# A change to a kernel

A Trainium2 kernel in raw Bass. Each change is traced through the code before it is run; then its result is given, and at the end why.

## The inputs

From the reference program:

~~~python
D_MODEL = 1024
BATCH = 1
SEQ = 256
DEPTH = 2
N_MIXERS = 2
N_SSM_LAYERS = (DEPTH + 1) // 2
N_ATTN_LAYERS = DEPTH // 2
SSM_WIDTH = D_MODEL
SSM_GROUP = 16
SSM_GROUPS = SSM_WIDTH // SSM_GROUP
SSM_STATE = 64
DT_MIN = 1e-3
DT_MAX = 1e-1
HEAD_DIM = 128
N_HEADS = D_MODEL // HEAD_DIM
ATTN_WIDTH = N_HEADS * HEAD_DIM
ROT_DIM = HEAD_DIM // 4
ROPE_THETA = 500000.0
MOBA_BLOCK = 256
MOBA_TOPK = 3
Q_CHUNK = 128
NORM_EPS = 1e-6
MLA_HEADS = 8
MLA_NOPE = 64
MLA_ROPE = 32
MLA_V = 64
MLA_Q_RANK = 256
MLA_KV_RANK = 128
Q_BLOCK = 128
CONV_CH = 512
CONV_WIDTH = 31
RET_HEADS = 4
RET_DK = 128
RET_DV = 256
RET_CHUNK = 128
FFN_HIDDEN = -(-8 * D_MODEL // (3 * 256)) * 256
N_BRANCH = 3
ROPE_BASE = 10000.0
EPS = 1e-6
IN_SPLITS = (MLA_Q_RANK, MLA_KV_RANK, MLA_ROPE, 2 * CONV_CH,
             RET_HEADS * RET_DK, RET_HEADS * RET_DK, RET_HEADS * RET_DV, RET_HEADS * RET_DV,
             N_BRANCH * D_MODEL)
_drawn_inputs = setup_inputs
def setup_inputs(seed=0):
    out = dict(first_inputs(seed))
    for name, value in second_inputs(seed + 1).items():
        if name != "x":
            out[name + "_2"] = value
    return out
def setup_inputs(seed=0):
    import zlib
    import numpy as np
    out = dict(_drawn_inputs(seed))
    spreads = {}
    factors = {'norm_g': 3.538,
     'ssm_a_re': 43.493,
     'ssm_b_glu': 8.0,
     'attn_q_gain': 8.0,
     'attn_k_gain': 8.0,
     'ln_ffn_post_2': 16.783,
     'mla_q_norm_2': 21.819,
     'mla_kv_norm_2': 8.0,
     'conv_ln_g_2': 22.512,
     'conv_ln_b_2': 23.856,
     'ret_gn_g_2': 27.552,
     'ln_mix_post_2': 8.0,
     'ln_ffn_pre_2': 3.658,
     'conv_b_dw_2': 8.0,
     'ret_decay_logits_2': 29.72}
    for name, (base, spread) in spreads.items():
        noise = np.random.default_rng([zlib.crc32(name.encode()), seed]).standard_normal(out[name].shape)
        drawn = base * np.exp(spread * noise) if base else spread * noise
        out[name] = __import__('jax').numpy.asarray(drawn.astype(out[name].dtype))
    for name, factor in factors.items():
        out[name] = (out[name] * factor).astype(out[name].dtype)
    return out
~~~

## The kernel

This version passes the check below. Parts that the changes do not touch are left out, as marked.

~~~python
import math
from contextlib import ExitStack
import numpy as np
import concourse.bass as bass
from concourse import mybir
F32 = mybir.dt.float32
F32R = mybir.dt.float32r
I32 = mybir.dt.int32
ALU = mybir.AluOpType
ACT = mybir.ActivationFunctionType
AX = mybir.AxisListType.X
P = 128
SEQ = 256
TT = SEQ // P
D = 1024
DT = D // P
EPS = 1e-6
GROUPS, GROUP, STATE = 64, 16, 64
SUB = 8
NSUB = SEQ // SUB
Q = GROUPS // 2
PARTS = 4
PQ = Q // PARTS
PCOLS = D // PARTS
JB = P // NSUB
GB = GROUPS // PARTS // JB
HEADS, HD = 8, 128
ROT = HD // 4
DEPTH2 = 2
MLA_H, NOPE, ROPE, MV = 8, 64, 32, 64
MQK = NOPE + ROPE
QR, KVR = 256, 128
CONV, TAPS = 512, 31
PAD = TAPS // 2
RH, RDK, RDV = 4, 128, 256
HID = 2816
HT = HID // P
FCH = 256
SIDE_TAPS = 10
R = 4
SLOT = 1024
def weight_plan():
    chunks = []
    def add(name, n, width, ktiles):
        slots = [(k, min(2, ktiles - k)) for k in range(0, ktiles, 2)]
        for i in range(n):
            chunks.append((f"{name}{i}", width, slots))
# ... lines 48 to 65 left out
    slot, off, table, slots = 0, 0, {}, []
    for c, (name, width, parts) in enumerate(chunks):
        table[name] = dict(index=c, width=width, first=slot, n=len(parts))
        for k, nk in parts:
# ... lines 70 to 73 left out
def rope_tables_host(dim, theta, n):
    half = dim // 2
    inv = (np.float32(theta) ** (-(np.arange(half, dtype=np.float32) * np.float32(2.0)) / np.float32(dim))).astype(np.float32)
    ang = np.arange(n, dtype=np.float32)[:, None] * inv[None, :]
    return np.cos(ang.astype(np.float64)).astype(np.float32), np.sin(ang.astype(np.float64)).astype(np.float32)
C_ID, C_MASK = 0, 128
C_COS1 = C_MASK + TT * SEQ
C_SIN1 = C_COS1 + TT * ROT // 2
C_DF = C_SIN1 + TT * ROT // 2
C_DB = C_DF + TT * SEQ
C_INVR = C_DB + TT * SEQ
C_INVM = C_INVR + RDK // 2
N_CONST = C_INVM + ROPE // 2
N_ANG = GROUPS // 2 + RDK + ROPE
NORMS = ["hn", "h1"] + [f"L{l}.{n}" for l in range(DEPTH2) for n in ("h", "h2")]
# ... lines 89 to 103 left out
TWO_PI = 2.0 * math.pi
PI_A = 6.28125
PI_B = float(np.float32(round((TWO_PI - PI_A) * 2.0 ** 21) / 2.0 ** 21))
PI_C = TWO_PI - PI_A - PI_B
ROUND = 12582912.0
PI_IN = 3.1415925
class Count:
    def __init__(self):
        self.n = 0
    def __call__(self):
        self.n += 1
        return 1
def build(nc, stream, consts, x_in, ssm_ab, ssm_ldt, ssm_bc, rows, qk_gain, positions, decay, conv_p, lat_gain, out):
    table, slots, _ = weight_plan()
    NS = len(slots)
    u_scr = nc.dram_tensor("u_scratch", [SEQ, D], F32, kind="Internal").ap()
    y_scr = nc.dram_tensor("y_scratch", [SEQ, D], F32, kind="Internal").ap()
    ctx = ExitStack()
    with ctx:
        def sb(name, shape, dt=F32, scope=None):
            return (scope or ctx).enter_context(nc.sbuf_tensor(name, shape, dt))
        def sem(name):
            return ctx.enter_context(nc.semaphore(name))
# ... lines 127 to 229 left out
        acc = [[ctx.enter_context(nc.psum_tensor(f"acc{p}{t}", [P, 512], F32)) for t in range(TT)] for p in range(2)]
        tp = [ctx.enter_context(nc.psum_tensor(f"turned{i}", [P, 512], F32)) for i in range(2)]
        mx = [ctx.enter_context(nc.psum_tensor(f"mixed{i}", [P, 512], F32)) for i in range(2)]
# ... lines 233 to 354 left out
        dve_steps = sem("dve_steps")
# ... lines 356 to 360 left out
        def stats_of(name, n):
            if name not in stat_cols:
                stat_cols[name] = (sum(k for _, k in stat_cols.values()), n)
            a = stat_cols[name][0]
            return stat[:, a:a + n]
        def split_name(name):
            layer = int(name[1]) if name[0] == "L" else 0
            kind = name.split(".", 1)[1] if name[0] == "L" else name
            base = kind.rstrip("0123456789")
            return layer, base, int(kind[len(base):])
        def reader_of(name, t):
            l, kind, i = split_name(name)
            n = 2 * i + t + 1
            return {
# ... lines 375 to 377 left out
                "ssm_out.": (x_updated, n), "attn_out.": (x_updated, 4 + n),
                "attn_in.": (squares_made, n) if i < 4 else (v_copied, n - 8) if i < 6 else (attn_z_silu, n - 12),
                "lat.": (lat_copied, 2 * l + t + 1),
                "uq.": (mla_q_copied, 4 * l + n), "ukv.": (mla_v_copied, 4 * l + n),
# ... lines 382 to 389 left out
        GAINS = [("norm0", rows_normed, 2), ("d_skip", gelu_made, 4), ("b_glu", glu_biased, 4),
# ... lines 391 to 397 left out
        def gain_row(eng, name):
            n = gain_no[name]
            eng.wait_ge(gain_in[n % 2], 16 * (n // 2 + 1))
            return gains[:, n % 2, :]
        def chunks_ending(a, b):
            return [(n, c["first"] + c["n"]) for n, c in table.items() if a < c["first"] + c["n"] <= b]
        def splitter(make):
            state = [0]
            def upto(n):
                while state[0] < min(n, NS):
                    make(state[0])
                    state[0] += 1
            return upto
        def banks_of(eng, name):
            c = table[name]
            eng.wait_ge(slot_used, c["first"] + c["n"])
            return [acc[c["index"] % 2][t][:, 0:c["width"]] for t in range(TT)]
        block = ctx.enter_context(nc.Block())
        @block.tensor
        def _(pe):
            pos = 0
            acc_user = [None, None]
            mix_user = [None, None]
            def f_tiles(chunk):
                if ".uq." in chunk:
                    return c_hi, c_lo, 0
                if ".ukv." in chunk:
                    return c_hi, c_lo, QR // P
                if ".down." in chunk:
                    return h2_hi, h2_lo, 0
                if ".conv_o." in chunk:
                    return cf_hi, cf_lo, 0
                return (f0_hi, f0_lo, 0) if chunk.startswith("ssm_in") else (f_hi, f_lo, 0)
            def run(n):
                nonlocal pos
                for _ in range(n):
                    s = slots[pos]
                    c = table[s["chunk"]]
                    par, w = c["index"] % 2, s["width"]
                    hi, lo, k0 = f_tiles(s["chunk"])
                    first, last = pos == c["first"], pos == c["first"] + c["n"] - 1
                    pe.wait_ge(lo_made, pos + 1)
                    for t in range(TT):
                        if first and acc_user[par]:
                            who, value = reader_of(acc_user[par], t)
                            pe.wait_ge(who, value)
                        for kk in range(s["nk"]):
                            k = k0 + s["k"] + kk
                            wh = w_hi[:, pos % R, kk * w:(kk + 1) * w]
                            wl = w_lo[:, pos % R, kk * w:(kk + 1) * w]
                            xh, xl = (f[:, k, t * P:(t + 1) * P] for f in (hi, lo))
                            o = acc[par][t][:, 0:w]
                            pe.matmul(o, xh, wh, start=first and kk == 0, stop=False)
                            pe.matmul(o, xl, wh, start=False, stop=False)
                            i = pe.matmul(o, xh, wl, start=False, stop=last and kk == s["nk"] - 1)
                    i.then_inc(slot_used, 1)
                    acc_user[par] = s["chunk"]
                    pos += 1
            def mix(name, who, value):
                n = len(mix_at)
                mix_at[name] = (n, pos)
                if mix_user[n % 2]:
                    pe.wait_ge(mix_user[n % 2][0], mix_user[n % 2][1])
                mix_user[n % 2] = (who, value)
                return mx[n % 2]
            def turn(name, ktiles, src, ready, feeds=False, late=None):
                start = len(turn_at)
                fed = start
                def feed(upto):
                    nonlocal fed
                    while fed < upto:
                        fed += 1
                        pe.wait_ge(turned_lo, fed)
                        run(1)
                for k in range(0, ktiles, 2):
                    if k == late:
                        feed(len(turn_at))
                    n = len(turn_at)
                    turn_at[f"{name}.{k // 2}"] = (n, pos)
                    if n >= 2:
                        pe.wait_ge(turned_lo, n - 1)
                    for t in range(TT):
                        who, value = ready(t, k)
                        pe.wait_ge(who, value)
                        for kk in range(min(2, ktiles - k)):
                            i = pe.transpose(tp[n % 2][:, kk * SEQ + t * P:kk * SEQ + (t + 1) * P], src(t, k + kk), ident)
                    i.then_inc(turned, 1)
                    if feeds:
                        feed(n - 1)
                if feeds:
                    feed(len(turn_at))
            def split_made():
                pe.wait_ge(turned_lo, len(turn_at))
            def tiles_of(tensor):
                return lambda t, k: tensor[:, t, k * P:(k + 1) * P]
            pe.wait_ge(consts_in, 16)
            turn("hn", DT, tiles_of(hT), lambda t, k: (rows_normed, t + 1), True)
            run(12)
            def taps_and_turned_b(qd):
                pe.wait_ge(b_mats_made, qd + 1)
# ... lines 498 to 505 left out
                def turned_b(n):
                    b = mix(f"ssm{qd}.bt{n}", b_T_copied, 4 * qd + n + 1)
                    for k in range(4):
                        c, q = divmod(4 * n + k, PQ)
                        i = pe.transpose(b[:, k * P:(k + 1) * P], bm[:, c, q, :], ident)
                    i.then_inc(mixed, 1)
# ... lines 512 to 536 left out
            def outputs(qd):
                pe.wait_ge(toeplitz_in, 16 * SUB * (qd + 1))
                for e in range(2):
                    if qd > 0:
                        pe.wait_ge(y_copied, 2 * qd - 1 + e)
                    for j in range(JB):
                        for g in range(e, GB, 2):
                            col = (GB * j + g) * GROUP
                            o = tp[e][32 * j:32 * j + 32, (g // 2) * P:(g // 2 + 1) * P]
                            pe.matmul(o, ug[:, qd % 2, g, j * NSUB:(j + 1) * NSUB], mm[:, qd % 2, :, col:col + GROUP],
                                      start=(g == e), stop=False, skip_group_check=True)
                pe.wait_ge(states_made, qd + 1)
                pe.wait_ge(c_mats_made, qd + 1)
                for q in range(PQ):
                    for c in range(2):
                        for e in range(2):
                            o = tp[e][32 * (q // 2):32 * (q // 2) + 32, (q % 2) * P:(q % 2 + 1) * P]
                            rowsel = slice(64 * e, 64 * e + 64)
                            i = pe.matmul(o, st[rowsel, qd % 2, c, q, :], cm[rowsel, qd % 2, c, q, :], start=False,
                                          stop=(c == 1), skip_group_check=True)
                            if q == PQ - 1 and c == 1:
                                i.then_inc(y_ready, 1)
            taps_and_turned_b(0)
# ... lines 560 to 573 left out
                def fill_gap():
                    nonlocal spare
                    n = min(per_gap, spare)
                    run(n)
                    spare -= n
# ... lines 579 to 612 left out
            pe.wait_ge(attn_qk_roped, 8)
            heads("attn", HEADS, HD, HD, lambda t, h: qT[:, t, h * HD:(h + 1) * HD],
                  lambda t, h: kT[:, t, h * HD:(h + 1) * HD], lambda t, h: vT[:, t, h * HD:(h + 1) * HD],
                  a_qk, a_p, a_pt, 0, True, lambda h: 2 * (h // 4) + 2, 13, 1)
            turn("attn_o", DT, tiles_of(hT), lambda t, k: (attn_rows, t + 1), True)
            run(4)
            for l in range(DEPTH2):
# ... lines 620 to 625 left out
                for n in range(2):
                    b = mix(f"L{l}.cin{n}", conv_in, 2 * l + n + 1)
                    for kk in range(2):
                        for t in range(TT):
                            k = 2 * n + kk
                            x = pe.transpose(b[:, kk * SEQ + t * P:kk * SEQ + (t + 1) * P], ga[:, t, k * P:(k + 1) * P], ident)
                    x.then_inc(mixed, 1)
# ... lines 633 to 700 left out
            def load_u(qd):
                sp.wait_ge(u_stored[qd // 2], 16 * TT)
                if qd > 1:
                    sp.wait_ge(u_ordered, qd - 1)
                for j in range(JB):
                    col = qd * PCOLS + j * GB * GROUP
                    sp.dma_start(uk[32 * j:32 * j + 32, qd % 2, :, :],
                                   u_scr[:, col:col + GB * GROUP].rearrange("(k m) d -> k m d", m=SUB)).then_inc(u_sub_in[qd % 2], 16)
            def toeplitz(qd):
                sp.wait_ge(taps_copied, qd + 1)
                sp.wait_ge(toeplitz_zero, 1)
                if qd > 1:
                    sp.wait_ge(y_ready, 2 * qd - 2)
                taps = kts[:, :, :, :].rearrange("p q e c -> p (q e c)")
                for s in range(SUB):
                    sp.dma_start(mm[0:GROUP * (s + 1), qd % 2, s, :], taps[GROUP * (SUB - 1 - s):P, :]).then_inc(toeplitz_in, 16)
            def y_to_rows(qd):
                sp.wait_ge(y_copied, 2 * qd + 2)
                for j in range(JB):
                    col = qd * PCOLS + j * GB * GROUP
                    sp.dma_start(y_scr[:, col:col + GB * GROUP].rearrange("(k l) d -> k l d", l=SUB),
                                 yk[32 * j:32 * j + 32, :, :]).then_inc(y_stored, 16)
                sp.wait_ge(y_stored, 16 * JB * (qd + 1))
                cols = slice(qd * PCOLS, (qd + 1) * PCOLS)
                for t in range(TT):
                    sp.dma_start(yT[:, t, cols], y_scr[t * P:(t + 1) * P, cols]).then_inc(y_in, 16)
# ... lines 727 to 756 left out
        def _(act):
            pos = 0
            def make_hi(s):
                n = slots[s]["nk"] * slots[s]["width"]
                act.wait_ge(raw_in[s % R], 16 * (s // R + 1))
                if s >= R:
                    act.wait_ge(slot_used, s - R + 1)
                act.activation(w_hi[:, s % R, 0:n], raw[:, s % R, 0:n], ACT.Copy).then_inc(hi_made, 1)
            splits = splitter(make_hi)
            def take(name):
                n, p = mix_at[name]
                splits(p + R - 1)
                act.wait_ge(mixed, n + 1)
                return mx[n % 2]
            def run(n):
                nonlocal pos
                for name, end in chunks_ending(pos, pos + n):
                    splits(end + R - 1)
                    evac(name)
                pos += n
            def turn_hi(name, dst, ktiles, scale=1.0, k0=0, begin=0):
                for k in range(begin, ktiles, 2):
                    n, p = turn_at[f"{name}.{k // 2}"]
                    splits(p + R - 1)
                    act.wait_ge(turned, n + 1)
                    nk = min(2, ktiles - k)
                    act.activation(dst[:, k0 + k:k0 + k + nk, :], tp[n % 2][:, 0:nk * SEQ].rearrange("p (k t) -> p k t", t=SEQ),
                                   ACT.Copy, scale=scale).then_inc(turned_hi, 1)
            last_squares = None
            def squares(src, total, done, value, scale=1.0):
                nonlocal last_squares
                if last_squares:
                    act.wait_ge(last_squares[0], last_squares[1])
                act.activation(junk[:, 0:src.shape[1]], src, ACT.Square, scale=scale, accum_out=total).then_inc(done, 1)
                last_squares = (done, value)
            def square_sums(name, ready, value, each=1):
                a = stats_of(name, 4)
                for t in range(TT):
                    act.wait_ge(ready, value + t * each)
                    squares(xT[:, t, :], a[:, t:t + 1], norm_sums, 2 * NORMS.index(name) + t + 1)
# ... lines 797 to 867 left out
            def pair_c(qd):
                if qd > 0:
                    act.wait_ge(mixed, mix_at[f"ssm{qd - 1}.taps"][0] + 1)
                for e in range(2):
                    rowsel = slice(64 * e, 64 * e + 64)
                    for c in range(2):
                        x = act.activation(cp2[rowsel, c, :, e, :], bc[rowsel, 2 + c, :, PQ * qd:PQ * (qd + 1)].rearrange("p c q -> p q c"), ACT.Copy)
                    x.then_inc(c_paired, 1)
# ... lines 876 to 878 left out
                def turned_b(n):
                    b = take(f"ssm{qd}.bt{n}")
                    act.activation(bt[:, n // 2, 4 * (n % 2):4 * (n % 2) + 4, :], b[:, :].rearrange("p (q c) -> p q c", c=P),
                                   ACT.Copy).then_inc(b_T_copied, 1)
# ... lines 883 to 891 left out
            def y_out(qd):
                for e in range(2):
                    act.wait_ge(y_ready, 2 * qd + e + 1)
                    b = tp[e]
                    if qd > 0:
                        act.wait_ge(y_stored, 16 * JB * qd)
                    for g in range(GB // 2):
                        col = (2 * g + e) * GROUP
                        x = act.activation(yk[:, :, col:col + GROUP], b[:, g * P:(g + 1) * P].rearrange("p (l c) -> p l c", c=GROUP), ACT.Copy)
                    x.then_inc(y_copied, 1)
            def gelu_tanh(qd):
                act.wait_ge(gelu_in, qd + 1)
                act.activation(gw[:, :, :], gw[:, :, :], ACT.Tanh, scale=math.sqrt(2.0 / math.pi)).then_inc(gelu_tanh_made, 1)
            def u_groups(qd):
                act.wait_ge(u_sub_in[qd % 2], 16 * JB * (qd // 2 + 1))
                if qd > 0:
                    act.wait_ge(mixed, mix_at[f"ssm{qd - 1}.u"][0] + 1)
                act.activation(uo[:, :, :, :], uk[:, qd % 2, :, :].rearrange("p m (g c) -> p g m c", c=GROUP), ACT.Copy).then_inc(u_ordered, 1)
                b = take(f"ssm{qd}.u")
                if qd > 1:
                    act.wait_ge(y_ready, 2 * qd - 2)
                act.activation(ug[:, qd % 2, :, :], b[:, :].rearrange("p (g k) -> p g k", k=P), ACT.Copy).then_inc(u_groups_copied, 1)
# ... lines 914 to 934 left out
            run(19)
            def heads(tag, n_heads, dk, qk, probs, probs_t, stt, base, masked, spare, per_gap):
                def gap():
                    nonlocal spare
                    n = min(per_gap, spare)
                    run(n)
                    spare -= n
                for i in range(n_heads + 1):
# ... lines 943 to 950 left out
                    if i < n_heads:
                        b = take(f"{tag}.s{i}")
                        act.wait_ge(max_found, base + i + 1)
                        for t in range(TT):
                            src, col, scale = ((a_s[:, i % 2, t, :], t, 1.0) if masked else
                                               (b[:, t * SEQ:(t + 1) * SEQ], 6 + t, MQK ** -0.5))
                            act.activation(probs[:, i % 2, t, :], src, ACT.Exp, bias=stt[:, i % 2, col:col + 1], scale=scale,
                                           accum_out=stt[:, i % 2, 2 + t:3 + t]).then_inc(probs_made, 1)
                    gap()
            act.wait_ge(decay_abs, 1)
# ... lines 961 to 1021 left out
        def _(dve):
            count = Count()
            pos = 0
            def make_lo(s):
                n = slots[s]["nk"] * slots[s]["width"]
                dve.wait_ge(hi_made, s + 1)
                if s >= R:
                    dve.wait_ge(slot_used, s - R + 1)
                dve.tensor_tensor(w_lo[:, s % R, 0:n], raw[:, s % R, 0:n], w_hi[:, s % R, 0:n].bitcast(F32),
                                  ALU.subtract).then_inc(lo_made, 1)
            splits = splitter(make_lo)
            def take(name):
                n, p = mix_at[name]
                splits(p + R - 1)
                dve.wait_ge(mixed, n + 1)
                return mx[n % 2]
            def run(n):
                nonlocal pos
                for name, end in chunks_ending(pos, pos + n):
                    splits(end + R - 1)
                    evac(name)
                pos += n
            def turn_lo(name, hi, lo, ktiles, scale=1.0, k0=0, begin=0):
                for k in range(begin, ktiles, 2):
                    n, p = turn_at[f"{name}.{k // 2}"]
                    splits(p + R - 1)
                    dve.wait_ge(turned_hi, n + 1)
                    nk = min(2, ktiles - k)
                    dve.scalar_tensor_tensor(out=lo[:, k0 + k:k0 + k + nk, :].rearrange("p k t -> p (k t)"),
                                             in0=tp[n % 2][:, 0:nk * SEQ], scalar=scale,
                                             in1=hi[:, k0 + k:k0 + k + nk, :].rearrange("p k t -> p (k t)").bitcast(F32),
                                             op0=ALU.mult, op1=ALU.subtract).then_inc(turned_lo, 1)
            def stt(o, a, s, b, op0=ALU.mult, op1=ALU.mult):
                return dve.scalar_tensor_tensor(out=o, in0=a, scalar=s, in1=b, op0=op0, op1=op1)
            def tt(o, a, b, op):
                return dve.tensor_tensor(o, a, b, op)
            def ts(o, a, s1_, s2_, op0, op1=None):
                return dve.tensor_scalar(o, a, s1_, s2_, op0, op1) if op1 else dve.tensor_scalar(o, a, s1_, s2_, op0)
            def cmul(o_r, o_i, a_r, a_i, b_r, b_i, w):
                tt(w[0], a_r, b_r, ALU.mult).then_inc(dve_steps, count())
                tt(w[1], a_i, b_i, ALU.mult).then_inc(dve_steps, count())
                tt(w[2], a_r, b_i, ALU.mult).then_inc(dve_steps, count())
                tt(w[3], a_i, b_r, ALU.mult).then_inc(dve_steps, count())
                dve.wait_ge(dve_steps, count.n)
                tt(o_r, w[0], w[1], ALU.subtract).then_inc(dve_steps, count())
                tt(o_i, w[2], w[3], ALU.add).then_inc(dve_steps, count())
                dve.wait_ge(dve_steps, count.n)
            def apply_norm(no, gain):
                g = gain_row(dve, gain)
                a = stats_of(NORMS[no], 4)
                for t in range(TT):
                    dve.wait_ge(norm_roots, 2 * no + t + 1)
                    stt(hT[:, t, :], xT[:, t, :], a[:, 2 + t:3 + t], g).then_inc(rows_normed, 1)
            def evac(name):
                l, kind, i = split_name(name)
# ... lines 1077 to 1092 left out
                for t, b in enumerate(banks_of(dve, name)):
                    read = who[t][0]
                    if kind == "ssm_in.":
                        dve.wait_ge(z_tanh, 2 * (i - 2) + t + 1)
                        stt(zT[:, t, odd], zT[:, t, odd], 1.0, b, ALU.add).then_inc(read, 1)
                    elif kind == "glu." and name[0] != "L":
                        g = gain_row(dve, "b_glu")
# ... lines 1100 to 1104 left out
                    elif kind == "attn_in.":
                        dve.wait_ge(attn_z_tanh, 2 * (i - 6) + t + 1)
                        stt(szT[:, t, odd], szT[:, t, odd], 1.0, b, ALU.add).then_inc(read, 1)
                    elif kind == "glu.":
                        dve.wait_ge(conv_tanh_made, 2 * l + t + 1)
                        stt(ga[:, t, :], gt[:, t, :], 1.0, ga[:, t, :], ALU.add).then_inc(conv_glu_rows, 1)
                    elif kind == "ret." and i < 2:
                        ret_rope(l, i, t, b, read)
                    elif kind == "ret.":
                        dve.wait_ge(ret_g_tanh, 4 * l + 2 * (i - 4) + t + 1)
                        stt(rg[:, t, odd], rg[:, t, odd], 1.0, b, ALU.add).then_inc(read, 1)
                    elif kind == "mla_o.":
                        stt(gat[:, 0, t, cols], gat[:, 0, t, cols], 1.0, b, ALU.add).then_inc(read, 1)
                    elif kind in ("conv_o.", "ret_o."):
                        n = 1 if kind == "conv_o." else 2
                        stt(gat[:, n, t, cols], gat[:, n, t, cols], 1.0, b, ALU.add).then_inc(read, 1)
                        dve.wait_ge(read, who[t][1])
                        x = tt(gat[:, 0, t, cols], gat[:, 0, t, cols], gat[:, n, t, cols], ALU.add)
# ... lines 1123 to 1130 left out
                    elif kind == "ffn.":
                        n = HT * l + 2 * i + t
                        dve.wait_ge(ffn_tanh, n + 1)
                        stt(ft[:, i % 2, t, :], ft[:, i % 2, t, :], 1.0, b[:, 0:FCH], ALU.add).then_inc(dve_steps, count())
                        dve.wait_ge(dve_steps, count.n)
                        tt(fh[:, i % 2, t, :], ft[:, i % 2, t, :], b[:, FCH:2 * FCH], ALU.mult).then_inc(read, 1)
                if kind == "glu." and name[0] != "L":
                    for t in range(TT):
                        dve.wait_ge(glu_tanh, 2 * i + t + 1)
                        stt(yT[:, t, cols], junk[:, 512 * t:512 * (t + 1)], 1.0, yT[:, t, cols], ALU.add).then_inc(glu_rows_half, 1)
                        dve.wait_ge(glu_rows_half, 2 * i + t + 1)
                        tt(yT[:, t, cols], yT[:, t, cols], zT[:, t, cols], ALU.mult).then_inc(glu_rows, 1)
# ... lines 1143 to 1166 left out
            for w, quarter in ((sin_w, 0.0), (cos_w, 0.25)):
# ... lines 1168 to 1170 left out
                dve.wait_ge(dve_steps, count.n)
                stt(w, turns_w, -PI_A, ang, ALU.mult, ALU.add).then_inc(dve_steps, count())
                dve.wait_ge(dve_steps, count.n)
                stt(w, turns_w, -PI_B, w, ALU.mult, ALU.add).then_inc(dve_steps, count())
                dve.wait_ge(dve_steps, count.n)
                stt(w, turns_w, -PI_C, w, ALU.mult, ALU.add).then_inc(dve_steps, count())
                dve.wait_ge(dve_steps, count.n)
                if quarter:
                    ts(w, w, math.pi / 2, None, ALU.add).then_inc(dve_steps, count())
                    dve.wait_ge(dve_steps, count.n)
                last = ts(w, w, PI_IN, -PI_IN, ALU.min, ALU.max)
                if not quarter:
                    last.then_inc(dve_steps, count())
            last.then_inc(angles, 1)
            dve.wait_ge(sines, 1)
            dve.wait_ge(ssm_mag, 1)
# ... lines 1187 to 1189 left out
            dve.tensor_copy(par[:, 3:5, :], both[:, :, 0:Q]).then_inc(dve_steps, count())
            splits(R + 2)
            dve.wait_ge(dve_steps, count.n)
            c_, sn_, mag = par[:, 3, :], par[:, 4, :], par[:, 2, :]
# ... lines 1194 to 1201 left out
            dve.tensor_copy(par[:, 12, :], par[:, 13, :]).then_inc(turn_base, 1)
            splits(R + 4)
            wide = gw[:, :, :].rearrange("p t n -> p (t n)").rearrange("p (a t q) -> p a t q", a=4, q=Q)
            cmul(pw[:, 0, 2, :], pw[:, 1, 2, :], pw[:, 0, 1, :], pw[:, 1, 1, :], pw[:, 0, 1, :], pw[:, 1, 1, :], w4)
            for k, n in ((2, 2), (4, 4)):
                by = [pw[:, c, k:k + 1, :].broadcast_to([P, n, Q]) for c in range(2)]
                cmul(pw[:, 0, k + 1:k + 1 + n, :], pw[:, 1, k + 1:k + 1 + n, :], *by,
                     pw[:, 0, 1:1 + n, :], pw[:, 1, 1:1 + n, :], [wide[:, a, 0:n, :] for a in range(4)])
            for m in range(SUB):
# ... lines 1211 to 1213 left out
                else:
                    x.then_inc(powers_made, 1)
            splits(R + 6)
            den, rden, nr, t1, t2 = (par[:, k, :] for k in (5, 6, 7, 8, 9))
            f_r, f_i = par[:, 10, :], par[:, 11, :]
# ... lines 1219 to 1226 left out
            for o, a, b, op in ((f_r, lr, li, ALU.add), (f_i, li, lr, ALU.subtract)):
# ... lines 1228 to 1233 left out
                dve.wait_ge(dve_steps, count.n)
            splits(R + 7)
            dve.wait_ge(ssm_mats_in, 16)
            fbb = [f.unsqueeze(1).broadcast_to([P, GROUP, Q]) for f in (f_r, f_i)]
            w = [x[:, n:n + 512].rearrange("p (c q) -> p c q", q=Q) for x in (junk, flat) for n in (0, 512)]
            tt(w[0], bc[:, 0, :, :], fbb[0], ALU.mult).then_inc(dve_steps, count())
# ... lines 1240 to 1248 left out
            def b_mats(qd):
# ... lines 1250 to 1252 left out
                tmp = junk[:, :].rearrange("p (q m c) -> p q m c", m=SUB, c=GROUP)
                pr, pi = (pwb[:, c, :, q0:q0 + PQ].rearrange("p m q -> p q m").unsqueeze(3).broadcast_to([P, PQ, SUB, GROUP]) for c in range(2))
                fr, fi = (bc[:, c, :, q0:q0 + PQ].rearrange("p c q -> p q c").unsqueeze(2).broadcast_to([P, PQ, SUB, GROUP]) for c in range(2))
                o = [bm[:, c, :, :].rearrange("p q (m c) -> p q m c", c=GROUP) for c in range(2)]
                for n, (x0, x1, op) in enumerate(((fr, fi, ALU.subtract), (fi, fr, ALU.add))):
# ... lines 1258 to 1298 left out
                n = NSUB - 1
                tt(st[:, qd % 2, 0, :, 1:], s0[:, :, 0:n], s2__[:, :, 0:n], ALU.subtract).then_inc(dve_steps, count())
                tt(st[:, qd % 2, 1, :, 1:], g0[:, :, 0:n], g1[:, :, 0:n], ALU.add).then_inc(states_made, 1)
            def gelu(qd):
                dve.wait_ge(y_in, 16 * TT * (qd + 1))
                g = gain_row(dve, "d_skip")
                cols = slice(qd * PCOLS, (qd + 1) * PCOLS)
                y, u, gg = yT[:, :, cols], uT[:, :, cols], gw[:, :, :]
                dve.wait_ge(states_made, min(qd + 2, PARTS))
                if qd > 0:
                    dve.wait_ge(gelu_made, qd)
                tt(gg, u, g[:, cols].unsqueeze(1).broadcast_to([P, TT, PCOLS]), ALU.mult).then_inc(dve_steps, count())
                dve.wait_ge(dve_steps, count.n)
                tt(y, y, gg, ALU.add).then_inc(dve_steps, count())
                dve.wait_ge(dve_steps, count.n)
                tt(gg, y, y, ALU.mult).then_inc(dve_steps, count())
                dve.wait_ge(dve_steps, count.n)
                ts(gg, gg, 0.044715, 1.0, ALU.mult, ALU.add).then_inc(dve_steps, count())
                dve.wait_ge(dve_steps, count.n)
                tt(gg, gg, y, ALU.mult).then_inc(gelu_in, 1)
                dve.wait_ge(gelu_tanh_made, qd + 1)
                stt(y, gg, 1.0, y, ALU.add).then_inc(gelu_made, 1)
            splits(R + 9)
            b_mats(0)
            run(16)
            b_mats(1)
            for qd in range(PARTS):
                scan_states(qd)
                if qd + 2 < PARTS:
                    b_mats(qd + 2)
                if qd > 0:
                    gelu(qd - 1)
            turn_lo("y", f_hi, f_lo, DT - 2, 0.5)
            gelu(PARTS - 1)
            turn_lo("y", f_hi, f_lo, DT, 0.5, begin=DT - 2)
            run(8)
            turn_lo("yg", f_hi, f_lo, DT, 0.125)
            run(8)
            def qk_norm_rope(i):
                a = stats_of(f"qk{i}", 16)
                dst = (qT, kT)[i // 2]
                part = slice((i % 2) * 512, (i % 2 + 1) * 512)
                for t in range(TT):
                    dve.wait_ge(squares_made, 2 * i + t + 1)
                    dve.tensor_reduce(a[:, 4 * t:4 * t + 4], sq[:, t, :].rearrange("p (h d) -> p h d", d=HD), AX, ALU.add).then_inc(squares_summed, 1)
                dve.wait_ge(qk_roots, i + 1)
                dve.wait_ge(qk_gain_in, 32)
                v = [dst[:, t, part].rearrange("p (h d) -> p h d", d=HD) for t in range(TT)]
                for t in range(TT):
                    tt(v[t], v[t], a[:, 8 + 4 * t:12 + 4 * t].unsqueeze(2).broadcast_to([P, 4, HD]), ALU.mult).then_inc(dve_steps, count())
                dve.wait_ge(dve_steps, count.n)
                for t in range(TT):
                    tt(v[t], v[t], qkg[:, i // 2, :].unsqueeze(1).broadcast_to([P, 4, HD]), ALU.mult).then_inc(dve_steps, count())
                dve.wait_ge(dve_steps, count.n)
                half = ROT // 2
                if i > 0:
                    dve.wait_ge(attn_qk_roped, 2 * i)
                w = [[ropt[:, t, k, :].rearrange("p (h d) -> p h d", h=4) for k in range(4)] for t in range(TT)]
                for t in range(TT):
                    cs = [cst[:, c + t * half:c + (t + 1) * half].unsqueeze(1).broadcast_to([P, 4, half]) for c in (C_COS1, C_SIN1)]
                    x1, x2 = v[t][:, :, 0:half], v[t][:, :, half:ROT]
                    tt(w[t][0], x1, cs[0], ALU.mult).then_inc(dve_steps, count())
                    tt(w[t][1], x2, cs[1], ALU.mult).then_inc(dve_steps, count())
                    tt(w[t][2], x2, cs[0], ALU.mult).then_inc(dve_steps, count())
                    tt(w[t][3], x1, cs[1], ALU.mult).then_inc(dve_steps, count())
                dve.wait_ge(dve_steps, count.n)
                for t in range(TT):
                    tt(v[t][:, :, 0:half], w[t][0], w[t][1], ALU.subtract).then_inc(dve_steps, count())
                    tt(v[t][:, :, half:ROT], w[t][2], w[t][3], ALU.add).then_inc(attn_qk_roped, 1)
            def heads(tag, n_heads, dv, stt_, base, masked, out_of, spare, per_gap, extra):
                def gap():
                    nonlocal spare
                    n = min(per_gap, spare)
                    run(n)
                    spare -= n
                for i in range(n_heads + 1):
                    gap()
                    if i < n_heads:
                        b = take(f"{tag}.s{i}")
                        sc = b[:, :].rearrange("p (t k) -> p t k", t=TT)
                        m = stt_[:, i % 2, :]
                        if masked:
                            src = a_s[:, i % 2, :, :]
                            mask = cst[:, C_MASK:C_MASK + TT * SEQ].rearrange("p (t k) -> p t k", t=TT)
                            stt(src, sc, HD ** -0.5, mask, ALU.mult, ALU.add).then_inc(scores_masked, 1)
                            dve.wait_ge(scores_masked, base + i + 1)
                            dve.tensor_reduce(m[:, 0:2], src, AX, ALU.max, negate=True).then_inc(max_found, 1)
                        else:
                            dve.tensor_reduce(m[:, 0:2], sc, AX, ALU.max, negate=True).then_inc(dve_steps, count())
                            dve.wait_ge(dve_steps, count.n)
                            ts(m[:, 6:8], m[:, 0:2], MQK ** -0.5, None, ALU.mult).then_inc(max_found, 1)
                    extra(i)
                    gap()
                    if i > 0:
                        h = i - 1
                        dve.wait_ge(probs_made, 2 * (base + h + 1))
                        m = stt_[:, h % 2, :]
                        dve.reciprocal(m[:, 4:6], m[:, 2:4]).then_inc(dve_steps, count())
# ... lines 1397 to 1420 left out
            for k in range(19, 1, -2):
                stt(p_, p_, 1.0 / k, s2_, ALU.add, ALU.mult).then_inc(dve_steps, count())
                dve.wait_ge(dve_steps, count.n)
            stt(p_, p_, 1.0, s_, ALU.add, ALU.mult).then_inc(dve_steps, count())
            ts(e_, lgw[:, 5, :], 0.0, None, ALU.min).then_inc(dve_steps, count())
            dve.wait_ge(dve_steps, count.n)
            stt(lg[:, :], p_, -2.0, e_, ALU.mult, ALU.add).then_inc(lg_made, 1)
            heads("attn", HEADS, HD, a_st, 0, True, lambda t, h: hT[:, t, h * HD:(h + 1) * HD], 13, 1, lambda i: None)
            dve.wait_ge(outs_scaled, 2 * HEADS)
            dve.wait_ge(attn_z_silu, 4)
# ... lines 1431 to 1434 left out
            def latent(l):
                a = stats_of(f"L{l}.lat", 8)
                dve.wait_ge(lat_roots, l + 1)
                dve.wait_ge(layer_params_in, 48 * (l + 1))
                for t in range(TT):
                    stt(cnT[:, t, 0:QR], cT[:, t, 0:QR], a[:, 4 + t:5 + t], latp[:, 0:QR]).then_inc(dve_steps, count())
                    stt(cnT[:, t, QR:QR + KVR], cT[:, t, QR:QR + KVR], a[:, 6 + t:7 + t], latp[:, QR:QR + KVR]).then_inc(lat_rows, 1)
            def mla_rope(l):
                dve.wait_ge(mla_q_copied, 4 * (l + 1))
                half = ROPE // 2
                dve.wait_ge(conv_glu_rows, TT * (l + 1))
                for t in range(TT):
                    c, s = (mcs[:, k, t, :].unsqueeze(1).broadcast_to([P, MLA_H, half]) for k in range(2))
                    x1, x2 = mq[:, t, :, NOPE:NOPE + half], mq[:, t, :, NOPE + half:MQK]
                    w = [mt[:, k, :, :] for k in range(4)]
# ... lines 1450 to 1458 left out
                for t in range(TT):
# ... lines 1460 to 1467 left out
                    dve.wait_ge(dve_steps, count.n)
                    every = [x.unsqueeze(1).broadcast_to([P, MLA_H, half]) for x in w]
                    tt(mk[:, t, :, NOPE:NOPE + half], every[0], every[1], ALU.subtract).then_inc(dve_steps, count())
                    tt(mk[:, t, :, NOPE + half:MQK], every[2], every[3], ALU.add).then_inc(mla_roped, 1)
            def ret_rope(l, i, t, b, read):
# ... lines 1473 to 1476 left out
                o = (rqT, rkT)[i][:, t, :].rearrange("p (h d) -> p h d", h=RH)
                c, s = (rcs[:, k, t, :].unsqueeze(1).broadcast_to([P, RH, half]) for k in range(2))
                if l + i + t > 0:
                    dve.wait_ge(ret_roped, 4 * l + 2 * i + t)
# ... lines 1481 to 1487 left out
            def residual(no, l, kind):
                a = stats_of(f"L{l}.{kind}post", 8)
                done = (mix_scaled if kind == "out." else ffn_scaled)
                dve.wait_ge(done, 4 * (l + 1))
                for t in range(TT):
                    dve.wait_ge(post_roots, 2 * no + t + 1)
                    stt(xT[:, t, :], hT[:, t, :], a[:, 6 + t:7 + t], xT[:, t, :], ALU.mult, ALU.add).then_inc(x_normed, 1)
            for l in range(DEPTH2):
                dve.wait_ge(x_updated, 8)
# ... lines 1497 to 1505 left out
                def taps(a, b):
                    dve.wait_ge(conv_in, 2 * (l + 1))
                    for n in range(a, b):
                        for k in range(4):
                            x = cp[:, k, n:n + SEQ]
                            if n == 0:
                                ts(cacc[:, k, :], x, cfp[:, k, 0:1], cfp[:, k, TAPS:TAPS + 1], ALU.mult, ALU.add).then_inc(dve_steps, count())
                            else:
                                dve.wait_ge(dve_steps, count.n - 3)
                                stt(cacc[:, k, :], x, cfp[:, k, n:n + 1], cacc[:, k, :], ALU.mult, ALU.add).then_inc(dve_steps, count())
                def extra(i):
                    own = TAPS - SIDE_TAPS
                    a, b = own * i // (MLA_H + 1), own * (i + 1) // (MLA_H + 1)
                    mid = (a + b) // 2
                    taps(a, mid)
                    splits(pos + R)
                    taps(mid, b)
                    if i == MLA_H:
                        dve.wait_ge(conv_side, l + 1)
                        dve.wait_ge(dve_steps, count.n)
                        flat = cacc[:, :, :].rearrange("p k t -> p (k t)")
                        tt(flat, flat, ga[:, :, :].rearrange("p t n -> p (t n)"), ALU.add).then_inc(conv_summed, 1)
                heads(f"L{l}.mla", MLA_H, MV, m_st, HEADS + MLA_H * l, False, lambda t, h: mo[:, t, h, :], 36, 2, extra)
                run(4)
                for h in range(RH):
# ... lines 1531 to 1571 left out
                flat = cacc[:, :, :].rearrange("p k t -> p (k t)")
                stt(flat, junk[:, :], 1.0, flat, ALU.add).then_inc(conv_silu, 1)
                dve.wait_ge(conv_hi, l + 1)
                stt(cf_lo[:, :, :].rearrange("p k t -> p (k t)"), flat, 0.5,
# ... lines 1576 to 1591 left out
        def _(pool):
            count = Count()
            def tt(o, a, b, op):
                return pool.tensor_tensor(o, a, b, op)
            def load_gain(n):
                if n >= 2:
                    pool.wait_ge(GAINS[n - 2][1], GAINS[n - 2][2])
                pool.dma_start(gains[:, n % 2, :], rows[n, :].partition_broadcast(P)).then_inc(gain_in[n % 2], 16)
            def roots(o, sums, size, done):
                width = o.shape[1]
                pool.tensor_scalar(o, sums, 1.0 / size, EPS, ALU.mult, ALU.add).then_inc(pool_steps, count())
                pool.wait_ge(pool_steps, count.n)
                tt(o, o, minus_half[:, 0:width], ALU.pow).then_inc(done, 1)
            def roots_of_norm(no):
                a = stats_of(NORMS[no], 4)
                for t in range(TT):
                    pool.wait_ge(norm_sums, 2 * no + t + 1)
                    roots(a[:, 2 + t:3 + t], a[:, t:t + 1], D, norm_roots)
# ... lines 1610 to 1619 left out
            pool.tensor_copy(v[:, 0:2, :], u8).then_inc(pool_steps, count())
            pool.tensor_copy(rho[:, :, :], par[:, 12, :].unsqueeze(2).broadcast_to([P, Q, NSUB])).then_inc(pool_steps, count())
            pool.wait_ge(pool_steps, count.n)
            pool.memset(rho[:, :, 0:1], 0.0).then_inc(pool_steps, count())
# ... lines 1624 to 1677 left out
            for n in range(2):
                pool.dma_start(qkg[:, n, :], qk_gain[n, :].partition_broadcast(P)).then_inc(qk_gain_in, 16)
            for i in range(4):
                pool.wait_ge(squares_summed, 2 * i + 2)
# ... lines 1682 to 1684 left out
            for l in range(DEPTH2):
# ... lines 1686 to 1731 left out
                g = gain_row(pool, f"L{l}.gn")
                tt(rg[:, :, :], rg[:, :, :], g.unsqueeze(1).broadcast_to([P, TT, D]), ALU.mult).then_inc(ret_g_gained, 1)
                a = stats_of(f"L{l}.conv", 6)
                pool.wait_ge(conv_stats, 2 * (l + 1))
# ... lines 1736 to 1763 left out
    table, slots, total = weight_plan()
# ... lines 1765 to 1790 left out
    parts, block, last = [], None, None
# ... lines 1792 to 1797 left out
    def pairs(x):
        x = x.reshape(Q, 2, STATE, *x.shape[2:])
        return np.moveaxis(x, 0, -1).reshape(2 * STATE, *x.shape[3:], Q)
    def gain_rows():
        rows = [a["norm_g"][0], a["ssm_d"][0], a["ssm_b_glu"][0], a["norm_g"][1]]
        for l in range(DEPTH2):
            rows += [a["ln_mix_pre_2"][l], a["ret_gn_g_2"][l], a["ln_mix_post_2"][l], a["ln_ffn_pre_2"][l], a["ln_ffn_post_2"][l]]
        return np.stack(rows)
# ... lines 1806 to 1822 left out
def kernel(**inputs):
# ... lines 1824 to 1827 left out
    for name, x in lay_out(inputs).items():
        x = np.ascontiguousarray(x)
        arrays[name + "_dram"] = x
        args[name] = nc.dram_tensor(name + "_dram", x.shape, mybir.dt.from_np(x.dtype), kind="ExternalInput").ap()
    args["out"] = nc.dram_tensor("out_dram", (P, TT, D), F32, kind="ExternalOutput").ap()
# ... lines 1833 to 1836 left out
~~~

## The check

Each version is built for the chip and then run in the instruction-level simulator with its race detector on. The run must end, and the outputs must be finite and agree with the reference within bounds. A version can fail by a data race, a semaphore race, a deadlock, NaN or inf, wrong values, a read of memory that it has not written, or a refusal by the build. The simulator fills memory that was never written with NaN and refuses most reads of bytes that still belong to an earlier tile.

## Change 1, to the kernel above

~~~diff
--- before.py
+++ after.py
@@ -448,8 +448,8 @@
                             xh, xl = (f[:, k, t * P:(t + 1) * P] for f in (hi, lo))
                             o = acc[par][t][:, 0:w]
                             pe.matmul(o, xh, wh, start=first and kk == 0, stop=False)
-                            pe.matmul(o, xl, wh, start=False, stop=False)
-                            i = pe.matmul(o, xh, wl, start=False, stop=last and kk == s["nk"] - 1)
+                            pe.matmul(o, xh, wl, start=False, stop=False)
+                            i = pe.matmul(o, xl, wh, start=False, stop=last and kk == s["nk"] - 1)
                     i.then_inc(slot_used, 1)
                     acc_user[par] = s["chunk"]
                     pos += 1
@@ -1341,14 +1341,18 @@
                 for t in range(TT):
                     dve.wait_ge(squares_made, 2 * i + t + 1)
                     dve.tensor_reduce(a[:, 4 * t:4 * t + 4], sq[:, t, :].rearrange("p (h d) -> p h d", d=HD), AX, ALU.add).then_inc(squares_summed, 1)
+                c = table[f"attn_in.{i}"]
+                if i < 3:
+                    splits(c["first"] + c["n"] + R)
                 dve.wait_ge(qk_roots, i + 1)
                 dve.wait_ge(qk_gain_in, 32)
                 v = [dst[:, t, part].rearrange("p (h d) -> p h d", d=HD) for t in range(TT)]
                 for t in range(TT):
-                    tt(v[t], v[t], a[:, 8 + 4 * t:12 + 4 * t].unsqueeze(2).broadcast_to([P, 4, HD]), ALU.mult).then_inc(dve_steps, count())
-                dve.wait_ge(dve_steps, count.n)
-                for t in range(TT):
-                    tt(v[t], v[t], qkg[:, i // 2, :].unsqueeze(1).broadcast_to([P, 4, HD]), ALU.mult).then_inc(dve_steps, count())
+                    for h in range(4):
+                        n = 8 + 4 * t + h
+                        stt(v[t][:, h, :], v[t][:, h, :], a[:, n:n + 1], qkg[:, i // 2, :]).then_inc(dve_steps, count())
+                if i < 3:
+                    splits(c["first"] + c["n"] + R + 1)
                 dve.wait_ge(dve_steps, count.n)
                 half = ROT // 2
                 if i > 0:
~~~

### Trace

1. Hunks in order.
 - Hunk 1, PE `run`: the second and third products swap, so the order is `xh·wh`, `xh·wl`, `xl·wh`. The bank `acc[par][t]`, the tiles `w_hi`, `w_lo` and the increment on `slot_used` are touched.
 - Hunk 2a, DVE `qk_norm_rope`: `c = table[...]` and, for `i < 3`, `splits(end + R)`, where end = `c["first"] + c["n"]`. It touches `w_lo`, `raw`, `w_hi`, `hi_made`, `lo_made`, `slot_used`.
 - Hunk 2b: two broadcast multiplies per t and the wait between them become four `stt` per t on `v[t][:, h, :]`, with scalar `a[:, n:n+1]` and `qkg[:, i // 2, :]`.
 - Hunk 2c: for `i < 3`, `splits(end + R + 1)` before the wait on `dve_steps`.

2. Hunk 1, flags. Does the bank still start and stop once? The first product keeps `start=first and kk == 0`, the second has `start=False, stop=False`, and the third carries `stop=last and kk == s["nk"] - 1`. For a four-slot chunk, slot 0 with kk=0 clears and overwrites; all the others add. The Trainium skill's PSUM page says a matmul without the first flag adds where the written bit is set. The output columns are the same `0:w` for all three, so every bit is set by the first. The sum is the same apart from fp32 rounding order.

3. Hunk 1, readiness. `wl` is now read one matmul earlier. `pe.wait_ge(lo_made, pos + 1)` stands before the t loop, so it covers both orders. `xl` is read later than before, so its wait still covers it. `i` is still bound to the last matmul issued, and matmuls complete in program order, so `slot_used` still means that all reads of the slot are over, those of `w_lo` included.

4. Name and scope in hunk 2a. Is `"attn_in.0"` a key? `chunks.append((f"{name}{i}", ...))` builds names with the trailing dot in the prefix, as `kind == "attn_in."` from `split_name` confirms. `c` is rebound before the second `splits` only if the code between does so: the lines between bind `v`, `t`, `h`, `n`. The later `for c in (C_COS1, C_SIN1)` is inside a comprehension and comes after.

5. First `splits`, by hand. The body of `weight_plan` is partly left out; `(DT = 8)` ktiles in pairs give four slots per chunk if attn_in takes all of `f_hi`, and 512 × 2 fills `SLOT = 1024`. Let chunk i end at E. DVE `run` already called `splits(E + R - 1)`, making lo up to index E+2. The new call adds index E+3. `make_lo(E+3)` waits `hi_made >= E+4` and `slot_used >= E`. The waits on `squares_made, 2 * i + t + 1` passed just before, and those squares come from chunk i's finished banks, so `slot_used >= E` has been reached.

6. Does ACT supply hi at E+3 without needing DVE beyond this point? ACT `run` does `splits(end + R - 1)` and then `evac`. Before evac of chunk i it holds hi up to E+2. After evac i, its next step is `splits(E + 4 + R - 1)`, which makes indices E+3 through E+6 before evac of chunk i+1. `make_hi(E+3)` waits `slot_used >= E`, true, and `raw_in`. The evac of chunk i on ACT made the squares already waited for; lines of `evac` are left out, so a further wait there cannot be seen.

7. Second `splits`. Index E+4 needs `hi_made >= E+5` and `slot_used >= E+1`. The latter means that PE has run slot E, the first of chunk i+1. PE needs `lo_made >= E+1`, satisfied long before, and the reader of the chunk that last used that bank. For i=1, chunk 2 reuses the bank of chunk 0: reader `squares_made, 1` and `2`, reached. For i=0, chunk 1 reuses the bank of the chunk before attn_in.0, `ssm_out.` with `x_updated`; the attn_in operand is derived from the updated x, so that reader is past. For i=2, chunk 3 needs chunk 1's `squares_made`, reached before chunk 2's.

8. Could PE be stopped at `pe.wait_ge(attn_qk_roped, 8)` before slot E of i=2? ACT has `run(19)` before heads and then spare 13: 19 + 13 = 32 = eight chunks of four. In slots counted from attn_in's first, chunk 2 ends at 12, so the wait wants 13 slots used, below 19. PE issues those before the head phase unless the partly omitted lines say otherwise. Slot E of i=0 is the 5th and of i=1 the 9th. ACT makes index E+4 with `slot_used >= E+1` during the same pre-evac `splits`, so the chain PE slot E, ACT hi E+4, DVE lo E+4 has no arrow back to this DVE position. The guard `i < 3` leaves i=3 as before.

9. Raw loads for E+3 and E+4. The `weights` lines on the loading queue are left out. Reuse of `raw[s % R]` for s = E+4 concerns slot E, whose lo was made earlier by `run`; no later lo of the new calls is needed for it. An unrelated wait on that queue cannot be checked from printed lines.

10. Overwriting in `make_lo(E+4)`: it writes `w_lo[(E+4) % 4]`, read by PE at slot E. The wait `slot_used >= E+1` covers the last matmul, now `xl·wh`, and the earlier `xh·wl`. For `w_hi`, `hi_made` orders the read, and ACT's next overwrite waits for `slot_used`, which itself follows `lo_made`. Since `splitter` keeps its state, later smaller `splits` calls do nothing, and each increment occurs once in order.

11. Hunk 2b, shapes. `v[t]` is [P, 4, 128]; `v[t][:, h, :]` is [P, 128]; `qkg[:, i // 2, :]` is [P, 128] by its use in the broadcast. The scalar column is `n = 8 + 4t + h`: t=0 gives 8..11, t=1 gives 12..15, inside the 16 columns and equal to the old `8+4t:12+4t`. `stt` defaults to mult, mult, so the result is (v·root)·gain, the old association. All operands are fp32 in SBUF starting at partition 0, legal for VectorE with a per-partition scalar.

12. Hunk 2b, waits. The removed `dve_steps` wait stood between two passes over the same v; now each element is read and written by one instruction. The eight `stt` regions are disjoint. Gains used earlier than before are covered by `qk_gain_in, 32`, and roots by `qk_roots, i + 1`, both ahead. `count()` advances eight times, and `dve.wait_ge(dve_steps, count.n)` follows hunk 2c before rope reads x1 and x2. The inserted lo ops increment only `lo_made`, leaving that count intact. The wait `attn_qk_roped, 2 * i` for the rope scratch remains.

13. Weighing. No fault follows from the printed lines. The riskiest new access is `make_lo(E + 4)`, which ties DVE to PE's first slot of the next chunk; a hang is the rival outcome. It is closed by `pe.wait_ge(who, value)` on readers already counted and by ACT calling `splits(end + R - 1)` before `evac`. The left-out weight loads and evac lines leave a small doubt. The forecast is that the version passes.

Verdict before the run: it passes the check (chance of passing: 90 in 100).

### Result

The version passed the check.

## Why change 1 passed

A near version deadlocked:

~~~text
DeadlockException: Deadlock detected!
simulate(): machine quiescent with 6 timeline(s) still parked — deadlock:
  Core 0: DVE waits for ACT, ACT waits for DVE.
  Core 0: DVE is stuck at I-10685 (EventSemaphore, just before kernel.py:1030): weights_hi_made (Sem107) is 51 and must be >= 52. ACT I-8310 (Activation, kernel.py:764) would add 1, but comes 2 instructions after I-8307, where ACT is stuck; 328 more instructions would add to it.
  Core 0: ACT is stuck at I-8307 (Activation, kernel.py:961): decay_abs (Sem120) is 0 and must be >= 1. DVE I-10715 (TensorTensor, kernel.py:1057) would add 1, but comes 25 instructions after I-10685, where DVE is stuck.
[cut]
~~~

From that version to this one:

~~~diff
--- before.py
+++ after.py
@@ -1343,5 +1343,6 @@
                     dve.tensor_reduce(a[:, 4 * t:4 * t + 4], sq[:, t, :].rearrange("p (h d) -> p h d", d=HD), AX, ALU.add).then_inc(squares_summed, 1)
                 c = table[f"attn_in.{i}"]
-                splits(c["first"] + c["n"] + R)
+                if i < 3:
+                    splits(c["first"] + c["n"] + R)
                 dve.wait_ge(qk_roots, i + 1)
                 dve.wait_ge(qk_gain_in, 32)
~~~

The rule comes from the code: `make_lo(s)` waits `hi_made >= s + 1`, so DVE may run ahead only to slots that ACT splits without a later DVE result.

Let E be a chunk's end slot. Before `evac`, ACT calls `splits(end + R - 1)`, making indices up to E + 2. The new DVE calls need E + 3 and E + 4. For `i < 3`, ACT goes on inside `run(19)` to the next chunk and calls `splits(E + 7)` first, supplying up to E + 6. PE's slot E, needed for index E + 4, waits for the accumulator's earlier reader, already past.

After `attn_in.3` no such call follows; ACT meets `act.wait_ge(decay_abs, 1)`. The near run shows it. DVE needs `weights_hi_made` 52 and finds 51. That fits E = 48: ACT's `splits(51)` made indices 0 to 50, and DVE's `splits(52)` asked for 51. ACT is stuck on `decay_abs` at I-8307, two instructions before I-8310; DVE's I-10715, which would raise `decay_abs`, comes 25 after I-10685, where DVE is stuck. The guard `if i < 3:` removes that request. The second call already carries the same guard here and is not in the printed difference. The largest remaining request, at i = 2, is `splits(49)`, below 51.

The trace in hindsight. Step 6 decided it: ACT's next `splits(E + 4 + R - 1)` gives E + 3 to E + 6 before the evac of chunk i + 1, and steps 7 and 8 clear PE's slot E. Step 8 notes that the guard leaves i = 3 unchanged but does not follow why it is needed: the `decay_abs` wait after ACT's `run(19)`. Step 5 assumed four slots per chunk; E = 48 and the 51 in the message agree with it. Step 6 rested on the left-out `evac`, step 8 on left-out PE lines and on an ACT `heads` call that is not printed, step 9 on the left-out loads. The pass settles for the simulator that none of these blocks the new calls; a chip run is not run.

To carry over. When one engine's work-ahead call is moved or enlarged in a loop, compare the largest index it requests in the last trip with what the supplying engine makes before its next wait on the requesting engine.
